# A change to a kernel

A Trainium2 kernel in raw Bass. Each change is traced through the code before it is run; then its result is given, and at the end why.

## The inputs

From the reference program:

~~~python
D_MODEL = 1024
BATCH = 1
SEQ = 256
DEPTH = 1
DEC_BATCH = 8
DEC_SEQ = 4
PAST_LEN = 2048
PAGE_SIZE = 128
CHUNK = 128
A_GROUPS = 8
A_WIDTH = D_MODEL
A_GROUP_DIM = A_WIDTH // A_GROUPS
CONV_CH = D_MODEL
CONV_WIDTH = 31
N_EXPERTS = 32
TOP_K = 4
D_EXPERT = D_MODEL
SWIGLU_LIMIT = 7.0
SWIGLU_ALPHA = 1.702
EXPERT_BLOCK = 128
EPS = 1e-5
PROJ_COLS = 2 * A_WIDTH + 2 * CONV_CH + 2 * D_MODEL
kernel_name = "gated_chunk_gmlp_conformer_moe_step"
_drawn_inputs = setup_inputs
def setup_inputs(seed: int = 0) -> dict:
    key = jax.random.key(seed)
    ks = iter(jax.random.split(key, 40))
    def nrm(shape, scale):
        return jax.random.normal(next(ks), shape, jnp.float32) * scale
    L, D, E, F = DEPTH, D_MODEL, N_EXPERTS, D_EXPERT
    return {
        "x_prompt": nrm((BATCH, SEQ, D), 1.0),
        "x_sample": nrm((DEC_BATCH, DEC_SEQ, D), 1.0),
        "cache_conv": nrm((L, DEC_BATCH, CONV_WIDTH - 1, CONV_CH), 0.5),
        "norm_mix_g": 1.0 + nrm((L, D), 0.02),
        "w_in": nrm((L, D, PROJ_COLS), D ** -0.5),
        "ln_v_g": 1.0 + nrm((L, A_WIDTH), 0.02),
        "ln_v_b": nrm((L, A_WIDTH), 0.02),
        "w_spatial": nrm((L, A_GROUPS, CHUNK, CHUNK), CHUNK ** -0.5),
        "b_spatial": 1.0 + nrm((L, A_GROUPS, CHUNK), 0.02),
        "w_branch_a": nrm((L, A_WIDTH, D), A_WIDTH ** -0.5),
        "conv_w": nrm((L, CONV_WIDTH, CONV_CH), CONV_WIDTH ** -0.5),
        "conv_b": nrm((L, CONV_CH), 0.02),
        "ln_conv_g": 1.0 + nrm((L, CONV_CH), 0.02),
        "ln_conv_b": nrm((L, CONV_CH), 0.02),
        "w_branch_b": nrm((L, CONV_CH, D), CONV_CH ** -0.5),
        "b_branch_b": nrm((L, D), 0.02),
        "b_gate_a": nrm((L, D), 0.02),
        "b_gate_b": nrm((L, D), 0.02),
        "w_out": nrm((L, D, D), D ** -0.5),
        "norm_ffn_g": 1.0 + nrm((L, D), 0.02),
        "w_router": nrm((L, D, E), D ** -0.5),
        "b_router": nrm((L, E), 0.01),
        "w_up": nrm((L, E, D, 2 * F), D ** -0.5),
        "b_up": nrm((L, E, 2 * F), 0.02),
        "w_down": nrm((L, E, F, D), F ** -0.5),
        "b_down": nrm((L, E, D), 0.02),
        "norm_final_g": 1.0 + nrm((D,), 0.02),
    }
def setup_inputs(seed=0):
    import zlib
    import numpy as np
    out = dict(_drawn_inputs(seed))
    spreads = {}
    factors = {'b_gate_a': 3.257, 'b_up': 5.465, 'b_down': 6.231, 'norm_final_g': 2.784}
    for name, (base, spread) in spreads.items():
        noise = np.random.default_rng([zlib.crc32(name.encode()), seed]).standard_normal(out[name].shape)
        drawn = base * np.exp(spread * noise) if base else spread * noise
        out[name] = __import__('jax').numpy.asarray(drawn.astype(out[name].dtype))
    for name, factor in factors.items():
        out[name] = (out[name] * factor).astype(out[name].dtype)
    return out
~~~

## The kernel

This version passes the check below. Parts that the changes do not touch are left out, as marked.

~~~python
import concourse.bass as bass
from concourse import mybir
from contextlib import ExitStack
F32 = mybir.dt.float32
I32 = mybir.dt.int32
ALU = mybir.AluOpType
ACT = mybir.ActivationFunctionType
AX = mybir.AxisListType
P = 128
D = 1024
KC = D // P
SEQ = 256
DB, DS = 8, 4
NS = DB * DS
T = SEQ + NS
NT = 3
ROWS = [P, P, NS]
W = 31
HIST = W - 1
SEG = HIST + DS
CB = HIST + SEQ + DB * SEG
G = 8
NE = 32
TOPK = 4
BLK = NE
QN = P // BLK
MAX_ROUNDS = -(-T // BLK)
MAX_ITEMS = NE + (T * TOPK) // BLK
COLUMN_MAX = MAX_ROUNDS * NE - 1
ROUND_BITS = 15 * NE
SLOTS = 12
SLOT = 2048
UP_SLOTS = 8
DOWN_SLOTS = SLOTS - UP_SLOTS
MIX_BLOCKS = 36
FILLS = MIX_BLOCKS // SLOTS
EPS = 1e-5
LIMIT = 7.0
ALPHA = 1.702
ABSENT = 4096.0
SENTINEL = 3.0e38
def token_slices(tt):
    return slice(tt * P, tt * P + ROWS[tt])
# ... lines 44 to 58 left out
def hybrid_layer(nc, a, out):
    with ExitStack() as ctx:
        def sb(name, shape, dt=F32):
            return ctx.enter_context(nc.sbuf_tensor(name, shape, dt))
        def sem(name):
            return ctx.enter_context(nc.semaphore(name))
# ... lines 65 to 81 left out
        WT = sb("WT", [P, G, P])
        WS = sb("WS", [NS, G, NS])
# ... lines 84 to 90 left out
        eps_col = sb("eps_col", [P, 1])
        glu_tail = sb("glu_tail", [P, KC, NS])
        ss = sb("ss", [P, 16])
# ... lines 94 to 104 left out
        def view(t, c):
            return t[:, :].rearrange("p (c t) -> p c t", c=c)
# ... lines 107 to 123 left out
        regs = {"big": big, "R1": R1, "R2": R2, "R4": R4}
        def carve(region, n, rows=P):
            lo = pos[region]
            pos[region] = lo + n
            assert pos[region] <= regs[region].shape[1]
            return regs[region][0:rows, lo:lo + n]
# ... lines 130 to 134 left out
        sel = carve("R1", NT * BLK).rearrange("p (t j) -> p t j", t=NT)
        comb = carve("R1", NT * P).rearrange("p (t q j) -> p t q j", t=NT, q=QN)
        lg = carve("R1", NT * NE).rearrange("p (t e) -> p t e", t=NT)
        combT = carve("R2", 2 * P + NS)
# ... lines 139 to 151 left out
        banks = ctx.enter_context(nc.psum_tensor("banks", [P, 8, 512], F32))
        bank = [banks[:, i, :] for i in range(8)]
        UP, TB, XB, DN = bank[0:4]
        low, high = banks[:, 0:4, :], banks[:, 4:8, :]
        row_out = (high[:, :, 0:256], high[:, :, 256:512])
        tail_out = (high[:, :, 0:256], low[:, :, 0:256])
        Y0 = bank[4]
# ... lines 159 to 162 left out
        xq_in = sem("xq_in")
        bdown_in, fing_in = sem("bdown_in"), sem("fing_in")
        stored, v_stored, st_stored = sem("stored"), sem("v_stored"), sem("st_stored")
        old_rows_stored = sem("old_rows_stored")
# ... lines 167 to 196 left out
        rank_ready, gT_ready, items_known = sem("rank_ready"), sem("gT_ready"), sem("items_known")
        sel_ready, gathered, rows_ready = sem("sel_ready"), sem("gathered"), sem("rows_ready")
        rows_turned, xT_ready = sem("rows_turned"), sem("xT_ready")
        raw_ready, raw_turned, biased = sem("raw_ready"), sem("raw_turned"), sem("biased")
        g1_ready, u1_ready, sig_ready, gs_ready, act_ready = (
            sem(n) for n in ("g1_ready", "u1_ready", "sig_ready", "gs_ready", "act_ready"))
        comb_ready, combT_turned, combT_ready = sem("comb_ready"), sem("combT_turned"), sem("combT_ready")
        out_ready, combined, y_added = (
            sem(n) for n in ("out_ready", "combined", "y_added"))
        squared3, y_ready = sem("squared3"), sem("y_ready")
        dve_step, act_step = sem("dve_step"), sem("act_step")
        NORM_MIX, GATE_A, GATE_B, B_B, CONV_B, LNC_G, LNC_B, NORM_FFN = range(8)
        vec_names = ["norm_mix_g", "b_gate_a", "b_gate_b", "b_branch_b", "conv_b", "ln_conv_g",
                     "ln_conv_b", "norm_ffn_g"]
        def col(v, c):
            return cols[:, v, c:c + 1]
        def make_link(eng, s):
            n = [0]
            def link(ins, base=None):
                n[0] += 1
                ins.then_inc(s, 1)
                eng.wait_ge(s, n[0] if base is None else base + n[0])
            link.count = n
            return link
        def mix_block_used(n):
            if n < 8:
                return c_proj, 2 * n + 2
            if n < 24:
                return proj, 2 * (n - 8) + 2
            if n < 32:
                return (yb_ready, ya_ready)[(n - 24) // 4], 2 * (n % 4) + 2
            return mo_ready, 5
        dev_inv = prod[:].rearrange("p b t k -> p (b t k)")[:, 0:T]
        def root(dst, src, scale, done=rooted):
            nc.scalar.activation(dst, src, ACT.Sqrt, bias=eps_col[0:src.shape[0], :], scale=scale
                                 ).then_inc(done, 1)
        def load_root_table():
            nc.scalar.activation(ss[:, 15:16], eps_col[:], ACT.Sqrt, bias=eps_col[:], scale=1.0)
        def copy_v(act, c):
            b = bank[4 + c % 2]
            act.wait_ge(v_transposed, c + 1)
            nc.scalar.copy(stage[:, 0:2, c * P:(c + 1) * P], b[:, 0:2 * P].rearrange("p (t d) -> p t d", t=2)
                           ).then_inc(v_rows, 1)
            nc.scalar.copy(stage[0:NS, 2, c * P:(c + 1) * P], b[0:NS, 2 * P:3 * P]).then_inc(v_rows, 1)
        def add_output(dve, rows, tt):
            dst = xt[:, tt, :].rearrange("p (q n) -> p q n", q=QN)
            nc.vector.tensor_tensor(dst, dst, rows, ALU.add).then_inc(y_added, 1)
        def add_quarters(dve, rows):
            nc.vector.tensor_tensor(xq[:], xq[:], rows, ALU.add).then_inc(y_added, 1)
        def turn_v(pe, tr, c):
            pe.wait_ge(act_evac, c + 1)
            if c >= 2:
                pe.wait_ge(v_rows, 2 * (c - 1))
            for tt in range(NT):
                ins = tr(bank[4 + c % 2][0:ROWS[tt], tt * P:(tt + 1) * P], tmpc[:, c % 2, token_slices(tt)])
            ins.then_inc(v_transposed, 1)
        block = ctx.enter_context(nc.Block())
        @block.sync
        def _(sp):
            def load(dst, src, done):
                sp.dma_start(dst, src).then_inc(done, 16)
            def load_block(n):
                if n >= SLOTS:
                    sp.wait_ge(*mix_block_used(n - SLOTS))
                load(ring[:, n % SLOTS, :].rearrange("p (k n) -> p k n", k=KC if n < 32 else 2),
                     mix_block_source(n, a["w_in"], a["w_branch_a"], a["w_branch_b"], a["w_out"]),
                     slot_full[n % SLOTS])
# ... lines 264 to 282 left out
            for n in range(8, SLOTS):
                load_block(n)
            for q in range(QN):
                load(xq[q * NS:(q + 1) * NS, :], a["x_sample"].rearrange("b t d -> (b t) d")[:, q * 256:(q + 1) * 256],
                     xq_in)
# ... lines 288 to 292 left out
            def load_slot(e, k):
                if k < UP_SLOTS:
                    src = a["w_up"][0, bass.ds(e, 1), k * P:(k + 1) * P, :].rearrange("e p n -> (e p) n")
                    dst = ring[:, k, :]
                else:
                    j = k - UP_SLOTS
                    src = a["w_down"][0, bass.ds(e, 1), j * 256:(j + 1) * 256, :].rearrange(
                        "e (h p) n -> p (e h) n", p=P)
                    dst = ring[:, k, :].rearrange("p (h n) -> p h n", h=2)
                sp.dma_start(dst, src).then_inc(slot_full[k], 16)
# ... lines 303 to 306 left out
            with sp.Fori(1, NE) as e:
                before = sp.value_load(items_before[0:1, bass.ds(e - 1, 1)], min_val=0, max_val=MAX_ITEMS)
                for k in range(UP_SLOTS):
                    sp.wait_ge(up_used, before * UP_SLOTS + (k + 1))
                    load_slot(e, k)
                for j in range(DOWN_SLOTS):
                    sp.wait_ge(down_used, before * DOWN_SLOTS + (j + 1))
                    load_slot(e, UP_SLOTS + j)
            for tt in range(NT):
                sp.wait_ge(y_ready, tt + 1)
                if tt < 2:
                    sp.dma_start(out["y_prompt"][0, tt * P:(tt + 1) * P, :], xt[:, tt, :]).then_inc(stored, 16)
                else:
                    for q in range(QN):
                        sp.dma_start(out["y_sample"].rearrange("b t d -> (b t) d")[:, q * 256:(q + 1) * 256],
                                     xq[q * NS:(q + 1) * NS, :]).then_inc(stored, 16)
            sp.wait_ge(stored, 16 * (2 + QN))
            sp.wait_ge(old_rows_stored, 16)
            sp.wait_ge(v_stored, 16)
            sp.wait_ge(st_stored, 16 * (1 + DB))
        @block.gpsimd
        def _(pool):
# ... lines 329 to 333 left out
            nc.gpsimd.memset(bmask[:], 1.0).then_inc(const_step, 1)
            nc.gpsimd.memset(eps_col[:], EPS).then_inc(const_ready, 1)
            nc.gpsimd.iota(slot_ids[:], [[1, MAX_ROUNDS * BLK + BLK]], base=0, channel_multiplier=0,
                           allow_small_or_imprecise_dtypes=True).then_inc(const_step, 1)
# ... lines 338 to 378 left out
        def _(act):
            act.wait_ge(pads_zero, 1)
            for tt in range(NT):
                act.wait_ge(x_in[tt], 16)
                r = ROWS[tt]
                nc.scalar.activation(stage[0:r, tt, :], xs_rows if tt == 2 else xt[:, tt, :], ACT.Square,
                                     accum_out=ss[0:r, tt:tt + 1]).then_inc(squared, 1)
            act.wait_ge(const_ready, 4)
            act.wait_ge(squared, NT)
            root(ss[:, 4:4 + NT], ss[:, 0:NT], 1.0 / D)
            act.wait_ge(evac_early, 1)
            for c in range(KC):
                act.wait_ge(x_transposed, c + 1)
                nc.scalar.mul(hT[:, c, :], bank[c][:, 0:T], col(NORM_MIX, c)).then_inc(hT_ready, 1)
            for c in range(KC):
# ... lines 394 to 396 left out
                nc.scalar.activation(tmpc[:, c % 2, :], bank[4 * (c // 2 % 2) + 2 + c % 2][:, 0:T], ACT.Sigmoid)
                nc.scalar.copy(tmpv[:, c % 2, :], bank[4 * (c // 2 % 2) + c % 2][:, 0:T]).then_inc(gate_sig, 1)
            for n in range(4 * KC):
                kind, c = divmod(n, KC)
# ... lines 401 to 410 left out
                elif kind == 1:
# ... lines 412 to 416 left out
                    if c == 0:
                        for h in range(2):
                            act.wait_ge(st_transposed, 4 * (h + 1))
                            nc.scalar.copy(st_rows[0:HIST, 0, h * 512:(h + 1) * 512], bank[6][0:HIST, :]
                                           ).then_inc(st_ready, 1)
                        for h in range(2):
                            act.wait_ge(st_transposed, 8 + 4 * (h + 1))
                            nc.scalar.copy(st_rows[:, 1, h * 512:(h + 1) * 512], bank[7][0:NS, :]
                                           ).then_inc(st_ready, 1)
                        act.wait_ge(st_ready, 4)
# ... lines 427 to 430 left out
                elif kind == 2:
                    if c == 0:
                        act.wait_ge(st_stored, 16 * (1 + DB))
                    if c == 2:
                        act.wait_ge(v_stats, 1)
                        root(ss[:, 8:10], mv[:, 0:2, 1], 1.0)
                        root(ss[0:NS, 10:11], mv[0:NS, 2, 1:2], 1.0)
                        act.wait_ge(centered, 1)
                        nc.scalar.activation(sq, conv, ACT.Square).then_inc(sq_ready, 1)
# ... lines 440 to 454 left out
            def take_turned(tt, h):
                act.wait_ge(x2_transposed, 2 * tt + h + 1)
                nc.scalar.copy(hT[:, 4 * h:4 * h + 4, token_slices(tt)], bank[1 + h][:, :].rearrange("p (k t) -> p k t", k=4)
                               ).then_inc(h2T_ready, 1)
            def square_rows(tt):
                act.wait_ge(x2_ready, 2 * tt + 2)
                nc.scalar.activation(stage[:, tt, :], xt[:, tt, :], ACT.Square, accum_out=ss[:, tt:tt + 1]
                                     ).then_inc(squared2, 1)
                act.wait_ge(squared2, tt + 1)
                root(ss[:, 4 + tt:5 + tt], ss[:, tt:tt + 1], 1.0 / D, rooted2)
            act.wait_ge(ya_evac, 2 * KC)
            for q in range(QN):
                act.dma_start(out_sb[q * BLK:(q + 1) * BLK, :], a["b_down"][0, :, q * 256:(q + 1) * 256]
                              ).then_inc(bdown_in, 16)
            square_rows(0)
            take_turned(0, 0)
# ... lines 471 to 475 left out
            act.wait_ge(x2_ready, 5)
            nc.scalar.activation(stageq, xq[:], ACT.Square, accum_out=ss[:, 2:3]).then_inc(quarters_squared, 1)
            act.wait_ge(quarters_summed, 1)
            root(ss[:, 6:7], bank[0][:, 256:257], 1.0 / D, rooted2)
            act.wait_ge(inverted2, 3)
            nc.scalar.mul(stageq, xq[:], ss[:, 6:7]).then_inc(rows_kept, 1)
            act.wait_ge(shifted, 1)
            nc.scalar.activation(gates[:], gates[:], ACT.Exp).then_inc(exped, 1)
            act.dma_start(fing, a["norm_final_g"].rearrange("(l d) -> l d", l=1).to_broadcast([P, D])
                          ).then_inc(fing_in, 16)
            for q in range(QN):
                act.dma_start(fingq[q * NS:(q + 1) * NS, :],
                              a["norm_final_g"][q * 256:(q + 1) * 256].rearrange("(l d) -> l d", l=1).to_broadcast([NS, 256])
                              ).then_inc(fing_in, 16)
            def take_rows(i):
                act.wait_ge(gathered, i + 1)
                nc.scalar.copy(xg, XB[:, 0:256]).then_inc(rows_ready, 1)
            def take_raw(i):
                act.wait_ge(up_used, i * UP_SLOTS + UP_SLOTS)
                nc.scalar.copy(raw, UP[:, :]).then_inc(raw_ready, 1)
            def finish(i):
                act.wait_ge(g1_ready, i + 1)
                nc.scalar.activation(sg.rearrange("p (c t) -> p c t", c=4), lin.rearrange("p (c t) -> p c t", c=4)[:, :, 0:64],
                                     ACT.Sigmoid, scale=ALPHA).then_inc(sig_ready, 1)
                act.wait_ge(combT_turned, i + 1)
                nc.scalar.copy(combT, TB[:, 0:T]).then_inc(combT_ready, 1)
                act.wait_ge(down_used, i * DOWN_SLOTS + DOWN_SLOTS)
                nc.scalar.copy(out_sb, DN[:, 0:256]).then_inc(out_ready, 1)
            take_rows(0)
            act.wait_ge(gT_ready, 1)
            nc.scalar.copy(combT, TB[:, 0:T]).then_inc(combT_ready, 1)
            act.wait_ge(items_known, 1)
            bodies = act.value_load(n_bodies[0:1, 0:1], min_val=NE - 1, max_val=MAX_ITEMS - 1)
            with act.Fori(0, bodies) as i:
                nc.scalar.activation(ss[:, 15:16], eps_col[:], ACT.Sigmoid)
                take_raw(i)
                take_rows(i + 1)
                finish(i)
            take_raw(bodies)
            finish(bodies)
            load_root_table()
            for tt in range(2):
                act.wait_ge(y_added, bodies * NT + (NT + tt + 1))
                nc.scalar.activation(stage[:, tt, :], xt[:, tt, :], ACT.Square, accum_out=ss[:, tt:tt + 1]
                                     ).then_inc(squared3, 1)
                act.wait_ge(squared3, tt + 1)
                root(ss[:, 4 + tt:5 + tt], ss[:, tt:tt + 1], 1.0 / D, rooted2)
            act.wait_ge(y_added, bodies * NT + (NT + 3))
            nc.scalar.activation(stageq, xq[:], ACT.Square, accum_out=ss[:, 2:3]).then_inc(quarters_squared, 1)
            act.wait_ge(quarters_summed, 2)
            root(ss[:, 6:7], UP[:, 0:1], 1.0 / D, rooted2)
        @block.vector
        def _(dve):
            link = make_link(dve, dve_step)
            V = nc.vector
            V.memset(ss[:], 1.0).then_inc(pads_zero, 1)
            dve.wait_ge(const_ready, 4)
            V.tensor_copy(rep4[:], ident[0:DS, 0:DS].unsqueeze(1).to_broadcast([DS, DB, DS])
                          ).then_inc(ws_raw, 1)
            V.tensor_copy(below_q[:], below[0:NS, 0:NS].unsqueeze(1).to_broadcast([NS, QN, NS])).then_inc(row_mask, 1)
            V.tensor_reduce(same_row[:, 0, :], ident[:].rearrange("p (q t) -> p t q", q=QN), AX.X, ALU.add
                            ).then_inc(row_mask, 1)
            dve.wait_ge(row_mask, 2)
            V.tensor_copy(same_row[:, 1:QN, :], same_row[:, 0:1, :].to_broadcast([P, QN - 1, NS])).then_inc(row_mask, 1)
            dve.wait_ge(pe_early, 1)
            V.tensor_copy(cols[:].rearrange("p v c -> p (v c)"), bank[7][:, 0:8 * KC]).then_inc(evac_early, 1)
            dve.wait_ge(rooted, 1)
            link(V.reciprocal(ss[:, 4:4 + NT], ss[:, 4:4 + NT]))
            for tt in range(NT):
                r = ROWS[tt]
                V.tensor_scalar(stage[0:r, tt, :], xs_rows if tt == 2 else xt[:, tt, :], ss[0:r, 4 + tt:5 + tt], None,
                                ALU.mult).then_inc(xs_ready, 1)
            dve.wait_ge(pe_early, 2)
# ... lines 549 to 564 left out
            def select(column):
                rank0 = column & ROUND_BITS
                expert = column & (NE - 1)
                for tt in range(NT):
                    ins = V.tensor_scalar(sel[:, tt, :], slot_ids[:, bass.ds(rank0, BLK)],
                                          rankm[:, tt, bass.ds(expert, 1)], None, ALU.is_equal)
                ins.then_inc(sel_ready, 1)
            def select_weighted(column):
                rank0 = column & ROUND_BITS
                expert = column & (NE - 1)
                for tt in range(NT):
                    ins = V.tensor_scalar(comb[:, tt], slot_ids[:, bass.ds(rank0, BLK)].unsqueeze(1).to_broadcast([P, QN, BLK]),
                                          rankm[:, tt, bass.ds(expert, 1)], gates[:, tt, bass.ds(expert, 1)],
                                          ALU.is_equal, ALU.mult)
                ins.then_inc(comb_ready, 1)
            def take_x(i):
                dve.wait_ge(rows_turned, i + 1)
                V.tensor_tensor(xT, XB[:, 256:512].rearrange("p (k t) -> p k t", k=KC),
                                cols[:, NORM_FFN, :].unsqueeze(2).to_broadcast([P, KC, BLK]), ALU.mult
                                ).then_inc(xT_ready, 1)
# ... lines 585 to 597 left out
            def convolve_sample(tiles):
                for c in tiles:
                    dve.wait_ge(prod_ready, DS * (c + 1))
                    tail = conv[:, c, SEQ:T]
                    V.tensor_reduce(tail, prod[:].rearrange("p b t k -> p (b t) k"), AX.X, ALU.add
                                    ).then_inc(prod_used, 1)
                    dve.wait_ge(prod_used, c + 1)
                    V.tensor_scalar(tail, tail, col(CONV_B, c), None, ALU.add).then_inc(conv_done, 1)
# ... lines 606 to 624 left out
            dve.wait_ge(rooted, 3)
            link(V.reciprocal(ss[:, 8:10], ss[:, 8:10]))
            link(V.reciprocal(ss[0:NS, 10:11], ss[0:NS, 10:11]))
            dve.wait_ge(lnv_in, 48)
            for tt in range(NT):
                r = ROWS[tt]
                row = stage[0:r, tt, :]
                link(V.tensor_scalar(row, row, mv[0:r, tt, 0:1], ss[0:r, 8 + tt:9 + tt], ALU.subtract, ALU.mult))
                link(V.tensor_tensor(row, row, lnv_g[0:r], ALU.mult))
                V.tensor_tensor(row, row, lnv_b[0:r], ALU.add).then_inc(v_normed, 1)
# ... lines 635 to 669 left out
            def add_mixed(tt, h):
                dve.wait_ge(mo_ready, 2 * tt + h + 1)
                dst = xt[:, tt, h * 512:(h + 1) * 512]
                V.tensor_tensor(dst, dst, bank[4 + 2 * tt + h][:, :], ALU.add).then_inc(x2_ready, 1)
            def keep_rows(tt):
                dve.wait_ge(rooted2, tt + 1)
                col2 = ss[:, 4 + tt:5 + tt]
                V.reciprocal(col2, col2).then_inc(inverted2, 1)
                dve.wait_ge(inverted2, tt + 1)
                if tt < 2:
                    V.tensor_scalar(stage[:, tt, :], xt[:, tt, :], col2, None, ALU.mult).then_inc(rows_kept, 1)
            def route(tt):
                r = ROWS[tt]
                dve.wait_ge(logits_ready, tt + 1)
                link(V.scalar_tensor_tensor(lx[0:r, tt, 0:NE], bank[(4, 6, 5)[tt]][0:r, 0:NE], ss[0:r, 4 + tt:5 + tt],
                                            br[0:r], ALU.mult, ALU.add))
                link(V.max(top8[0:r, tt, :], lx[0:r, tt, 0:NE]))
                link(V.tensor_copy(want8[0:r, tt, 0:TOPK], top8[0:r, tt, 0:TOPK]))
                link(V.match_replace(lr[0:r, tt, :], want8[0:r, tt, :], lx[0:r, tt, :], -SENTINEL))
                link(V.tensor_tensor(mask[0:r, tt, :], lr[0:r, tt, 0:NE], lx[0:r, tt, 0:NE], ALU.not_equal))
                V.tensor_scalar(rankm[0:r, tt, :], mask[0:r, tt, :], ABSENT, -ABSENT, ALU.mult, ALU.add
                                ).then_inc(routed, 1)
            def select_first(tt):
                V.tensor_scalar(sel[:, tt, :], slot_ids[:, 0:BLK], rankm[:, tt, 0:1], None, ALU.is_equal
                                ).then_inc(first_selected, 1)
# ... lines 695 to 700 left out
            keep_rows(1)
            dve.wait_ge(xq_in, 16 * QN)
            dve.wait_ge(mo_ready, 5)
            V.tensor_tensor(xq[:], xq[:], bank[0][:, 0:256], ALU.add).then_inc(x2_ready, 1)
            dve.wait_ge(x2_transposed, 5)
            V.tensor_copy(hT[:, :, SEQ:T].rearrange("p (q h) t -> p h q t", h=2),
                          bank[3][:, 0:256].rearrange("p (h q t) -> p h q t", h=2, q=QN)).then_inc(h2T_ready, 1)
            route(1)
            keep_rows(2)
# ... lines 710 to 722 left out
            link(V.tensor_tensor(gates[:], gates[:], mask[:], ALU.mult))
            link(V.tensor_reduce(ss[:, 12:12 + NT], gates[:], AX.X, ALU.add))
            link(V.reciprocal(ss[:, 12:12 + NT], ss[:, 12:12 + NT]))
            V.tensor_tensor(gates[:], gates[:], ss[:, 12:12 + NT].unsqueeze(2).to_broadcast([P, NT, NE]), ALU.mult
                            ).then_inc(gates_kept, 1)
            dve.wait_ge(gates_kept, 1)
            for tt in range(NT):
                ins = V.tensor_scalar(comb[:, tt], slot_ids[:, 0:BLK].unsqueeze(1).to_broadcast([P, QN, BLK]),
                                      rankm[:, tt, 0:1], gates[:, tt, 0:1], ALU.is_equal, ALU.mult)
            ins.then_inc(comb_ready, 1)
            dve.wait_ge(counted, 1)
            for r in range(1, MAX_ROUNDS):
                ins = V.tensor_scalar(need[:, r - 1, :], DN[:, 0:NE], float(BLK * r), None, ALU.is_gt)
            link(ins)
            link(V.tensor_reduce(ends_a, need.rearrange("p r e -> p e r"), AX.X, ALU.add))
            link(V.tensor_scalar(ends_a, ends_a, 1.0, None, ALU.add))
            src, dst, step_by = ends_a, ends_b, 1
            while step_by < NE:
                V.tensor_copy(dst[:, 0:step_by], src[:, 0:step_by])
                link(V.tensor_tensor(dst[:, step_by:NE], src[:, step_by:NE], src[:, 0:NE - step_by], ALU.add))
                src, dst, step_by = dst, src, 2 * step_by
            link(V.tensor_scalar(started, src, item_ids[:, 0:1], None, ALU.is_le))
            V.tensor_reduce(item_expert, started, AX.X, ALU.add)
            link(V.tensor_tensor(begins, src, started, ALU.mult))
            link(V.tensor_reduce(item_begin, begins, AX.X, ALU.max))
            link(V.tensor_scalar(item_column, item_ids[:, 0:1], item_begin, float(BLK), ALU.subtract, ALU.mult))
            link(V.tensor_tensor(item_column, item_column, item_expert, ALU.add))
            link(V.tensor_scalar(item_expert, item_ids[:, 0:1], src[:, NE - 1:NE], None, ALU.is_lt))
            V.tensor_tensor(item_column, item_column, item_expert, ALU.mult).then_inc(listed, 1)
            V.tensor_scalar(items_before[:], src[0:1, :], 1.0, None, ALU.subtract)
            V.tensor_scalar(n_bodies[:], src[0:1, NE - 1:NE], 1.0, None, ALU.subtract)
            dve.wait_ge(list_turned, 1)
            V.tensor_copy(items[:], DN[0:1, 0:P]).then_inc(items_known, 1)
            dve.wait_ge(items_known, 1)
            select(dve.value_load(items[0:1, 1:2], min_val=0, max_val=COLUMN_MAX))
            dve.wait_ge(combined, 1)
            add_output(dve, row_out[0], 0)
            bodies = dve.value_load(n_bodies[0:1, 0:1], min_val=NE - 1, max_val=MAX_ITEMS - 1)
            lin3 = lin.rearrange("p (c t) -> p c t", c=4)
            sg3, gs3 = (t.rearrange("p (c t) -> p c t", c=4) for t in (sg, gs))
            def activate(i, column):
                dve.wait_ge(raw_turned, i + 1)
                bias = bupT[:, bass.ds(column & (NE - 1), 1), :].rearrange("p e f -> p (e f)")
                V.tensor_tensor(lin.rearrange("p (f t) -> p f t", f=16), TB[:, :].rearrange("p (f t) -> p f t", f=16),
                                bias.unsqueeze(2).to_broadcast([P, 16, BLK]), ALU.add).then_inc(biased, 1)
                dve.wait_ge(biased, i + 1)
                V.tensor_scalar(lin3[:, :, 0:64], lin3[:, :, 0:64], LIMIT, None, ALU.min).then_inc(g1_ready, 1)
            def swish(i):
                V.tensor_scalar(lin3[:, :, 64:P], lin3[:, :, 64:P], LIMIT, -LIMIT, ALU.min, ALU.max).then_inc(u1_ready, 1)
                dve.wait_ge(g1_ready, i + 1)
                dve.wait_ge(sig_ready, i + 1)
                V.tensor_tensor(gs3, lin3[:, :, 0:64], sg3, ALU.mult).then_inc(gs_ready, 1)
                dve.wait_ge(u1_ready, i + 1)
                dve.wait_ge(gs_ready, i + 1)
                V.scalar_tensor_tensor(actT.rearrange("p c q t -> p c (q t)"), lin3[:, :, 64:P], 1.0, gs3, ALU.add, ALU.mult
                                       ).then_inc(act_ready, 1)
            def add_before(i, tt):
                dve.wait_ge(combined, i * NT + (tt + 1))
                add_output(dve, row_out[tt], tt) if tt < 2 else add_quarters(dve, XB[:, 0:256])
            with dve.Fori(0, bodies) as i:
                column, column1, column2 = (
                    dve.value_load(items[0:1, bass.ds(i + n, 1)], min_val=0, max_val=COLUMN_MAX) for n in range(3))
                activate(i, column)
                take_x(i + 1)
                swish(i)
                add_before(i, 2)
                dve.wait_ge(combT_turned, i + 1)
                select_weighted(column1)
                dve.wait_ge(gathered, i + 2)
                select(column2)
                add_before(i, 1)
                dve.wait_ge(combined, i * NT + (NT + 1))
                add_output(dve, row_out[0], 0)
            activate(bodies, dve.value_load(items[0:1, bass.ds(bodies, 1)], min_val=0, max_val=COLUMN_MAX))
            swish(bodies)
            add_before(bodies, 2)
            add_before(bodies, 1)
            def scale_rows(tt):
                dve.wait_ge(rooted2, NT + 1 + tt)
                V.reciprocal(ss[:, 4 + tt:5 + tt], ss[:, 4 + tt:5 + tt]).then_inc(inverted3, 1)
                dve.wait_ge(inverted3, 1 + tt)
                dst, g = (xq[:], fingq) if tt == 2 else (xt[:, tt, :], fing)
                V.scalar_tensor_tensor(dst, dst, ss[:, 4 + tt:5 + tt], g, ALU.mult, ALU.mult).then_inc(y_ready, 1)
            dve.wait_ge(fing_in, 16 * (1 + QN))
            for tt in range(NT):
                dve.wait_ge(combined, bodies * NT + (NT + tt + 1))
                add_output(dve, tail_out[tt], tt) if tt < 2 else add_quarters(dve, Y0[:, 256:512])
                if tt >= 1:
                    scale_rows(tt - 1)
            scale_rows(NT - 1)
        @block.tensor
        def _(pe):
            mm = nc.tensor.matmul
            def tr(dst, src):
                n = src.shape[0]
                return nc.tensor.transpose(dst, src, ident[0:n, 0:n])
            pe.wait_ge(const_ready, 4)
# ... lines 820 to 828 left out
            def sum_quarters(dst):
                mm(dst, same_row[:].rearrange("p q t -> p (q t)"), ss[:, 2:3], start=True, stop=True
                   ).then_inc(quarters_summed, 1)
            def gather():
                for tt in range(2):
                    gather_prompt(tt)
                gather_sample()
            def gather_prompt(tt):
                for q in range(QN):
                    mm(XB[q * BLK:(q + 1) * BLK, 0:256], sel[:, tt, :], stage[:, tt, q * 256:(q + 1) * 256],
                       start=tt == 0, stop=False)
            def gather_sample():
                for q in range(QN):
                    row = slice(q * NS, (q + 1) * NS)
                    ins = mm(XB[row, 0:256], sel[row, 2, :], stageq[row, :], start=False, stop=True)
                ins.then_inc(gathered, 1)
            def turn_rows(i):
                pe.wait_ge(rows_ready, i + 1)
                turned = XB[:, 256:512].rearrange("p (q h t) -> p h q t", q=QN, h=2)
                for h in range(2):
                    ins = tr(turned[:, h], xg[:, h * P:(h + 1) * P])
                ins.then_inc(rows_turned, 1)
            def combine(tt, rows):
                for q in range(QN):
                    ins = mm(rows[:, q, :],
                             combT[q * BLK:(q + 1) * BLK, tt * P:(tt + 1) * P],
                             out_sb[q * BLK:(q + 1) * BLK, :], start=True, stop=True)
                ins.then_inc(combined, 1)
            def combine_sample(dst):
                for q in range(QN):
                    row = slice(q * BLK, (q + 1) * BLK)
                    ins = mm(dst[row, :], combT[row, SEQ:T], out_sb[row, :], start=True, stop=True)
                ins.then_inc(combined, 1)
            def project(n, h, dst, src):
                w = ring[:, n % SLOTS, :].rearrange("p (k n) -> p k n", k=KC)
                if h == 0:
                    pe.wait_ge(slot_full[n % SLOTS], 16 * (n // SLOTS + 1))
                for k in range(KC):
                    ins = mm(dst[:, 0:T], w[:, k, h * P:(h + 1) * P], src[:, k, :], start=k == 0, stop=k == KC - 1)
                return ins
# ... lines 869 to 957 left out
            def wout(k):
                return ring[:, SLOTS - KC // 2 + k // 2, (k % 2) * D:(k % 2 + 1) * D]
            def mix_rows(tt, h):
                for k in range(KC):
                    if tt == 0 and h == 0:
                        pe.wait_ge(ya_evac, 2 * k + 2)
                        if k % 2 == 0:
                            pe.wait_ge(slot_full[SLOTS - KC // 2 + k // 2], 16 * FILLS)
                    ins = mm(bank[4 + 2 * tt + h][:, :], gaT[:, k, token_slices(tt)], wout(k)[:, h * 512:(h + 1) * 512],
                             start=k == 0, stop=k == KC - 1)
                ins.then_inc(mo_ready, 1)
            def mix_sample(ks):
                for k in ks:
                    for q in range(QN):
                        ins = mm(bank[0][q * NS:(q + 1) * NS, 0:256], gaT[:, k, SEQ:T], wout(k)[:, q * 256:(q + 1) * 256],
                                 start=k == 0, stop=k == KC - 1)
                return ins
            def turn_x2(tt, h):
                pe.wait_ge(x2_ready, 2 * tt + h + 1)
                if tt == 1:
                    pe.wait_ge(h2T_ready, h + 1)
                for k in range(4):
                    ins = tr(bank[1 + h][:, k * P:(k + 1) * P], xt[:, tt, h * 512 + k * P:h * 512 + (k + 1) * P])
                ins.then_inc(x2_transposed, 1)
            def logits(tt):
                for k in range(KC):
                    ins = mm(bank[(4, 6)[tt]][:, 0:NE], hT[:, k, token_slices(tt)], wr[:, k, :],
                             start=k == 0, stop=k == KC - 1)
                ins.then_inc(logits_ready, 1)
# ... lines 987 to 1024 left out
            mm(DN[:, 0:NE], ones[0:NS, :], mask[0:NS, 2, :], start=False, stop=True).then_inc(counted, 1)
            for tt in range(2):
                pe.wait_ge(first_selected, tt + 1)
                pe.wait_ge(rows_kept, tt + 1)
                gather_prompt(tt)
            pe.wait_ge(first_selected, 3)
            pe.wait_ge(rows_kept, 3)
            gather_sample()
            turn_rows(0)
            def up(k, fills):
                pe.wait_ge(slot_full[k], fills)
                for g in range(4):
                    ins = mm(UP[g * BLK:(g + 1) * BLK, :], xT[:, k, :], ring[:, k, g * 512:(g + 1) * 512],
                             start=k == 0, stop=k == UP_SLOTS - 1)
                ins.then_inc(up_used, 1)
            def down(j, fills):
                pe.wait_ge(slot_full[UP_SLOTS + j], fills)
                for h in range(2):
                    f = 2 * j + h
                    for q in range(QN):
                        ins = mm(DN[q * BLK:(q + 1) * BLK, 0:256], actT[:, f % 4, f // 4, :],
                                 ring[:, UP_SLOTS + j, h * D + q * 256:h * D + (q + 1) * 256],
                                 start=f == 0, stop=f == KC - 1)
                ins.then_inc(down_used, 1)
            def turn_raw(i):
                pe.wait_ge(raw_ready, i + 1)
                for c in range(4):
                    ins = tr(TB[:, c * P:(c + 1) * P], raw[:, c * P:(c + 1) * P])
                ins.then_inc(raw_turned, 1)
            def combine_before(i, rows):
                pe.wait_ge(rows_ready, rows)
                pe.wait_ge(y_added, i * NT + 1)
                combine(1, row_out[1])
                combine_sample(XB[:, 0:256])
            def turn_weights(i):
                pe.wait_ge(comb_ready, i + 1)
                pe.wait_ge(biased, i + 1)
                for tt in range(NT):
                    r = ROWS[tt]
                    ins = tr(TB[:, tt * P:tt * P + r], comb[0:r, tt].rearrange("p q j -> p (q j)"))
                ins.then_inc(combT_turned, 1)
            pe.wait_ge(xT_ready, 1)
            for k in range(UP_SLOTS):
                up(k, 16 * (FILLS + 1))
                if k == 4:
                    pe.wait_ge(gates_kept, 1)
                    for tt in range(NT):
                        r = ROWS[tt]
                        for q in range(QN):
                            ins = mm(TB[q * NE:(q + 1) * NE, tt * P:tt * P + r], gates[0:r, tt, :], ident[0:r, 0:r],
                                     start=True, stop=True)
                    ins.then_inc(gT_ready, 1)
                if k == 6:
                    pe.wait_ge(bdown_in, 16 * QN)
                    pe.wait_ge(combT_ready, 1)
                    combine(0, row_out[0])
            pe.wait_ge(listed, 1)
            tr(DN[0:1, 0:P], item_column).then_inc(list_turned, 1)
            pe.wait_ge(items_known, 1)
            bodies = pe.value_load(n_bodies[0:1, 0:1], min_val=NE - 1, max_val=MAX_ITEMS - 1)
            with pe.Fori(0, bodies) as i:
                here, after = (
                    (pe.value_load(items[0:1, bass.ds(i + n, 1)], min_val=0, max_val=COLUMN_MAX) & (NE - 1)) * 16
                    + 16 * (FILLS + 1) for n in range(2))
                pe.wait_ge(sel_ready, i + 1)
                gather()
                turn_raw(i)
                combine_before(i, i + 2)
                turn_rows(i + 1)
                turn_weights(i)
                pe.wait_ge(xT_ready, i + 2)
                for k in range(UP_SLOTS):
                    up(k, after)
                    if k == 1:
                        pe.wait_ge(act_ready, i + 1)
                    if 1 <= k <= DOWN_SLOTS:
                        down(k - 1, here)
                    if k == 6:
                        pe.wait_ge(combT_ready, i + 2)
                        pe.wait_ge(out_ready, i + 1)
                        pe.wait_ge(y_added, i * NT + NT)
                        combine(0, row_out[0])
            last = (pe.value_load(items[0:1, bass.ds(bodies, 1)], min_val=0, max_val=COLUMN_MAX) & (NE - 1)) * 16 \
                + 16 * (FILLS + 1)
            turn_raw(bodies)
            combine_before(bodies, bodies + 1)
            turn_weights(bodies)
            pe.wait_ge(act_ready, bodies + 1)
            for j in range(DOWN_SLOTS):
                down(j, last)
            pe.wait_ge(combT_ready, bodies + 2)
            pe.wait_ge(out_ready, bodies + 1)
            pe.wait_ge(y_added, bodies * NT + NT)
            for tt in range(2):
                combine(tt, tail_out[tt])
            pe.wait_ge(y_added, bodies * NT + (NT + 1))
            tr(Y0[:, 256:384], ident[:])
            combine_sample(Y0[:, 256:512])
            pe.wait_ge(quarters_squared, 2)
            pe.wait_ge(y_added, bodies * NT + (NT + 2))
            sum_quarters(UP[:, 0:1])
INPUTS = ["x_prompt", "x_sample", "cache_conv", "norm_mix_g", "w_in", "ln_v_g", "ln_v_b", "w_spatial", "b_spatial",
          "w_branch_a", "conv_w", "conv_b", "ln_conv_g", "ln_conv_b", "w_branch_b", "b_branch_b", "b_gate_a",
          "b_gate_b", "w_out", "norm_ffn_g", "w_router", "b_router", "w_up", "b_up", "w_down", "b_down",
          "norm_final_g"]
OUTPUTS = {"y_prompt": (1, SEQ, D), "y_sample": (DB, DS, D), "conv_state_prompt": (1, 1, HIST, D),
           "conv_state_sample": (1, DB, HIST, D), "chunk_v_sample": (1, DB, DS, D)}
def kernel(**inputs):
    import numpy as np
    import concourse.bacc as bacc
    from concourse.bass_utils import run_bass_kernel_spmd
    nc = bacc.Bacc("TRN2", target_bir_lowering=False, num_devices=1)
    arrays, a, out = {}, {}, {}
    for name in INPUTS:
        x = np.ascontiguousarray(inputs[name])
        arrays[f"in_{name}"] = x
        a[name] = nc.dram_tensor(f"in_{name}", x.shape, F32, kind="ExternalInput").ap()
    for name, shape in OUTPUTS.items():
        out[name] = nc.dram_tensor(f"out_{name}", shape, F32, kind="ExternalOutput").ap()
    hybrid_layer(nc, a, out)
    result = run_bass_kernel_spmd(nc, [arrays], core_ids=[0]).results[0]
    return tuple(result[f"out_{name}"] for name in OUTPUTS)
~~~

## The check

Each version is built for the chip and then run in the instruction-level simulator with its race detector on. The run must end, and the outputs must be finite and agree with the reference within bounds. A version can fail by a data race, a semaphore race, a deadlock, NaN or inf, wrong values, a read of memory that it has not written, or a refusal by the build. The simulator fills memory that was never written with NaN and refuses most reads of bytes that still belong to an earlier tile. The race detector takes semaphore waits and drains, with what follows from them, as order. Queue order serves between TensorE's matmuls and transposes, except in the row-tile case below; on another engine it does not order a compute instruction's write after an earlier compute instruction's read, whatever the distance. It also counts as data races, when nothing orders them, two engines on one PSUM bank and 32-partition quadrant, reads included; two matmuls from different row tiles of one tiling mode into one bank and quadrant; and two Pool instructions in which different Q7 cores both read or both write the same 16 partitions, the cores being counted from each operand's start partition. A wait on an engine's compute instruction covers its earlier compute instructions. Most reads of SBUF or PSUM bytes last written under another tensor's name are refused, padding included.

## Change 1, to the kernel above

~~~diff
--- before.py
+++ after.py
@@ -498,12 +498,15 @@
                 nc.scalar.activation(sg.rearrange("p (c t) -> p c t", c=4), lin.rearrange("p (c t) -> p c t", c=4)[:, :, 0:64],
                                      ACT.Sigmoid, scale=ALPHA).then_inc(sig_ready, 1)
                 act.wait_ge(combT_turned, i + 1)
+                act.wait_ge(combined, i * NT + NT)
                 nc.scalar.copy(combT, TB[:, 0:T]).then_inc(combT_ready, 1)
                 act.wait_ge(down_used, i * DOWN_SLOTS + DOWN_SLOTS)
                 nc.scalar.copy(out_sb, DN[:, 0:256]).then_inc(out_ready, 1)
             take_rows(0)
             act.wait_ge(gT_ready, 1)
             nc.scalar.copy(combT, TB[:, 0:T]).then_inc(combT_ready, 1)
+            act.wait_ge(bdown_in, 16 * QN)
+            nc.scalar.copy(ss[:, 14:15], eps_col[:]).then_inc(out_ready, 1)
             act.wait_ge(items_known, 1)
             bodies = act.value_load(n_bodies[0:1, 0:1], min_val=NE - 1, max_val=MAX_ITEMS - 1)
             with act.Fori(0, bodies) as i:
@@ -515,12 +518,12 @@
             finish(bodies)
             load_root_table()
             for tt in range(2):
-                act.wait_ge(y_added, bodies * NT + (NT + tt + 1))
+                act.wait_ge(y_added, bodies * NT + (NT + tt + 2))
                 nc.scalar.activation(stage[:, tt, :], xt[:, tt, :], ACT.Square, accum_out=ss[:, tt:tt + 1]
                                      ).then_inc(squared3, 1)
                 act.wait_ge(squared3, tt + 1)
                 root(ss[:, 4 + tt:5 + tt], ss[:, tt:tt + 1], 1.0 / D, rooted2)
-            act.wait_ge(y_added, bodies * NT + (NT + 3))
+            act.wait_ge(y_added, bodies * NT + (NT + 4))
             nc.scalar.activation(stageq, xq[:], ACT.Square, accum_out=ss[:, 2:3]).then_inc(quarters_squared, 1)
             act.wait_ge(quarters_summed, 2)
             root(ss[:, 6:7], UP[:, 0:1], 1.0 / D, rooted2)
@@ -755,8 +758,7 @@
             V.tensor_copy(items[:], DN[0:1, 0:P]).then_inc(items_known, 1)
             dve.wait_ge(items_known, 1)
             select(dve.value_load(items[0:1, 1:2], min_val=0, max_val=COLUMN_MAX))
-            dve.wait_ge(combined, 1)
-            add_output(dve, row_out[0], 0)
+            V.memset(ss[:, 13 + NT - 1:13 + NT], 0.0).then_inc(y_added, 1)
             bodies = dve.value_load(n_bodies[0:1, 0:1], min_val=NE - 1, max_val=MAX_ITEMS - 1)
             lin3 = lin.rearrange("p (c t) -> p c t", c=4)
             sg3, gs3 = (t.rearrange("p (c t) -> p c t", c=4) for t in (sg, gs))
@@ -777,11 +779,12 @@
                 V.scalar_tensor_tensor(actT.rearrange("p c q t -> p c (q t)"), lin3[:, :, 64:P], 1.0, gs3, ALU.add, ALU.mult
                                        ).then_inc(act_ready, 1)
             def add_before(i, tt):
-                dve.wait_ge(combined, i * NT + (tt + 1))
+                dve.wait_ge(combined, i * NT + (1, NT, 2)[tt])
                 add_output(dve, row_out[tt], tt) if tt < 2 else add_quarters(dve, XB[:, 0:256])
             with dve.Fori(0, bodies) as i:
                 column, column1, column2 = (
                     dve.value_load(items[0:1, bass.ds(i + n, 1)], min_val=0, max_val=COLUMN_MAX) for n in range(3))
+                add_before(i, 0)
                 activate(i, column)
                 take_x(i + 1)
                 swish(i)
@@ -791,8 +794,7 @@
                 dve.wait_ge(gathered, i + 2)
                 select(column2)
                 add_before(i, 1)
-                dve.wait_ge(combined, i * NT + (NT + 1))
-                add_output(dve, row_out[0], 0)
+            add_before(bodies, 0)
             activate(bodies, dve.value_load(items[0:1, bass.ds(bodies, 1)], min_val=0, max_val=COLUMN_MAX))
             swish(bodies)
             add_before(bodies, 2)
@@ -1046,16 +1048,18 @@
                                  ring[:, UP_SLOTS + j, h * D + q * 256:h * D + (q + 1) * 256],
                                  start=f == 0, stop=f == KC - 1)
                 ins.then_inc(down_used, 1)
-            def turn_raw(i):
+            def turn_raw(i, rows):
                 pe.wait_ge(raw_ready, i + 1)
                 for c in range(4):
+                    if c == 3:
+                        pe.wait_ge(rows_ready, rows)
                     ins = tr(TB[:, c * P:(c + 1) * P], raw[:, c * P:(c + 1) * P])
                 ins.then_inc(raw_turned, 1)
-            def combine_before(i, rows):
-                pe.wait_ge(rows_ready, rows)
+            def combine_first(i):
+                pe.wait_ge(combT_ready, i + 1)
+                pe.wait_ge(out_ready, i + 1)
                 pe.wait_ge(y_added, i * NT + 1)
-                combine(1, row_out[1])
-                combine_sample(XB[:, 0:256])
+                combine(0, row_out[0])
             def turn_weights(i):
                 pe.wait_ge(comb_ready, i + 1)
                 pe.wait_ge(biased, i + 1)
@@ -1074,10 +1078,6 @@
                             ins = mm(TB[q * NE:(q + 1) * NE, tt * P:tt * P + r], gates[0:r, tt, :], ident[0:r, 0:r],
                                      start=True, stop=True)
                     ins.then_inc(gT_ready, 1)
-                if k == 6:
-                    pe.wait_ge(bdown_in, 16 * QN)
-                    pe.wait_ge(combT_ready, 1)
-                    combine(0, row_out[0])
             pe.wait_ge(listed, 1)
             tr(DN[0:1, 0:P], item_column).then_inc(list_turned, 1)
             pe.wait_ge(items_known, 1)
@@ -1088,40 +1088,41 @@
                     + 16 * (FILLS + 1) for n in range(2))
                 pe.wait_ge(sel_ready, i + 1)
                 gather()
-                turn_raw(i)
-                combine_before(i, i + 2)
+                combine_first(i)
+                turn_raw(i, i + 2)
+                combine_sample(XB[:, 0:256])
                 turn_rows(i + 1)
                 turn_weights(i)
+                pe.wait_ge(y_added, i * NT + 2)
+                combine(1, row_out[1])
                 pe.wait_ge(xT_ready, i + 2)
                 for k in range(UP_SLOTS):
                     up(k, after)
-                    if k == 1:
+                    if k == UP_SLOTS - DOWN_SLOTS:
                         pe.wait_ge(act_ready, i + 1)
-                    if 1 <= k <= DOWN_SLOTS:
-                        down(k - 1, here)
-                    if k == 6:
-                        pe.wait_ge(combT_ready, i + 2)
-                        pe.wait_ge(out_ready, i + 1)
-                        pe.wait_ge(y_added, i * NT + NT)
-                        combine(0, row_out[0])
+                    if k >= UP_SLOTS - DOWN_SLOTS:
+                        down(k - (UP_SLOTS - DOWN_SLOTS), here)
             last = (pe.value_load(items[0:1, bass.ds(bodies, 1)], min_val=0, max_val=COLUMN_MAX) & (NE - 1)) * 16 \
                 + 16 * (FILLS + 1)
-            turn_raw(bodies)
-            combine_before(bodies, bodies + 1)
+            combine_first(bodies)
+            turn_raw(bodies, bodies + 1)
+            combine_sample(XB[:, 0:256])
             turn_weights(bodies)
+            pe.wait_ge(y_added, bodies * NT + 2)
+            combine(1, row_out[1])
             pe.wait_ge(act_ready, bodies + 1)
             for j in range(DOWN_SLOTS):
                 down(j, last)
             pe.wait_ge(combT_ready, bodies + 2)
-            pe.wait_ge(out_ready, bodies + 1)
-            pe.wait_ge(y_added, bodies * NT + NT)
+            pe.wait_ge(out_ready, bodies + 2)
+            pe.wait_ge(y_added, bodies * NT + (NT + 1))
             for tt in range(2):
                 combine(tt, tail_out[tt])
-            pe.wait_ge(y_added, bodies * NT + (NT + 1))
+            pe.wait_ge(y_added, bodies * NT + (NT + 2))
             tr(Y0[:, 256:384], ident[:])
             combine_sample(Y0[:, 256:512])
             pe.wait_ge(quarters_squared, 2)
-            pe.wait_ge(y_added, bodies * NT + (NT + 2))
+            pe.wait_ge(y_added, bodies * NT + (NT + 3))
             sum_quarters(UP[:, 0:1])
 INPUTS = ["x_prompt", "x_sample", "cache_conv", "norm_mix_g", "w_in", "ln_v_g", "ln_v_b", "w_spatial", "b_spatial",
           "w_branch_a", "conv_w", "conv_b", "ln_conv_g", "ln_conv_b", "w_branch_b", "b_branch_b", "b_gate_a",
~~~

### Trace

1. Hunks, in order.
- ACT `finish`: adds `wait_ge(combined, i*NT + NT)` before the `combT` copy.
- ACT pre-loop: waits `bdown_in` 64, copies `eps_col` into `ss[:, 14:15]`, increments `out_ready`.
- ACT tail: `y_added` waits rise by 1.
- DVE pre-loop: `wait_ge(combined, 1)` and `add_output` replaced by `V.memset(ss[:, 15:16], 0.0).then_inc(y_added, 1)` (13 + 3 - 1 = 15).
- DVE `add_before`: `combined` offsets become (1, 3, 2); tt 0 moves to the loop head and the tail.
- PE: `turn_raw` gains a `rows_ready` wait; `combine_first` replaces `combine_before`; the pre-loop `combine(0)` goes; the loop order becomes gather, combine 0, turn_raw, combine_sample, turn_rows, turn_weights, combine 1; `down` moves to k = 4..7; tail counts rise by 1.
- Banks: UP 0, TB 1, XB 2, DN 3, `row_out[0]` and `row_out[1]` both in banks 4 to 7.

2. New counts. `combined` in trip i: 3i+1 (tile 0), 3i+2 (sample), 3i+3 (tile 1); this matches `(1, NT, 2)[tt]`. `y_added`: memset gives 1; trip i gives 3i+2 (tt 0), 3i+3 (sample), 3i+4 (tt 1). `out_ready`: the dummy copy gives 1, `finish(i)` gives i+2. `combT_ready`: 1 before the loop, `finish(i)` gives i+2. With b = bodies, the tail additions give 3b+2 to 3b+4, then 3b+5, 3b+6, 3b+7, which are ACT's new waits `NT+tt+2` and `NT+4`. The arithmetic is consistent.

3. Can the loop deadlock? Trip 0 on PE: `gather` (gathered 2). `combine_first(0)` needs `combT_ready` 1, `out_ready` 1, `y_added` 1, all produced before the loops. `turn_raw(0, 2)` needs `raw_ready` 1 (`up_used` 8, pre-loop) and `rows_ready` 2 (`take_rows(1)`, gathered 2). `turn_weights(0)` needs `biased` 1: DVE does `add_before(0, 0)` (combined 1), then `activate` (raw_turned 1). `y_added` 2 is met, `combine(1)` gives combined 3, which releases ACT's new wait in `finish(0)`. `xT_ready` 2 comes from `take_x(1)`; `act_ready` 1 needs `sig_ready` 1, issued ahead of the new wait. `down_used` 4 lets ACT give `out_ready` 2. Trip 1 needs `y_added` 4: DVE `add_before(0, 1)` after combined 3, `combT_turned` 1, gathered 2; met. Trip 10 needs `y_added` 31 and 32, `out_ready` 11; same pattern. In the tail PE needs `y_added` 3b+1, 3b+2, 3b+4, 3b+5, 3b+6, each produced after the matching `combined` value. SP's `down_used` waits only come later in each trip; slot refills for `after` depend on the previous item's `up_used`, already complete. No cycle appears.

4. Banks 4 to 7. `combine(0)` of trip i waits `y_added` 3i+1, the previous read of `row_out[1]`. DVE reads `row_out[0]` after combined 3i+1; `combine(1)` waits `y_added` 3i+2, that read's completion. The tail `combine(0, tail_out[0])` waits 3b+4; `tr(Y0[:, 256:384])` waits 3b+5. These waits close the banks.

5. Bank XB. Does `combine_sample(XB[:, 0:256])` overwrite gathered rows early? `pe.wait_ge(rows_ready, rows)` at c == 3 precedes it and covers `take_rows(i+1)`. DVE reads: `take_x(i+1)` and `add_quarters` come after `rows_turned` i+2, the last PE write to the bank in that trip. The next `gather` waits `sel_ready` i+2, from `select(column2)`, which follows both reads on DVE and so covers them. In the tail, `combine_first(b)` waits `y_added` 3b+1, covering the last loop read of XB. Closed by those lines.

6. `combT`, `out_sb`, TB, DN. The `combT` write in `finish(i)` now waits combined 3i+3, the last reader. The `out_sb` write follows the same wait on ACT's queue. The first `out_sb` read waits `out_ready` 1, issued after `bdown_in` 64, so the DMA has landed. `turn_raw(i+1)` rewrites TB after `combT_ready` i+2 in `combine_first`; `down` of trip i+1 rewrites DN after `out_ready` i+2. `up(0)` rewrites UP after `raw_ready` i+1. All ordered.

7. The new memset on `ss[:, 15:16]`. Who else writes column 15? Among others ACT, first instruction of every trip: `nc.scalar.activation(ss[:, 15:16], eps_col[:], ACT.Sigmoid)`. Is the trip-0 write ordered with the memset?
- DVE order: `tensor_copy(items...)`.then_inc(`items_known`), `wait_ge(items_known, 1)`, `select`, then the memset.
- ACT's waits before trip 0: gathered 1, `gT_ready` 1, `bdown_in` 64, `items_known` 1. `items_known` comes from a DVE instruction earlier than the memset, so it does not cover it. `gT_ready` and gathered 1 come from PE before `list_turned`, earlier still. ACT's first `y_added`-derived order arrives through `finish(0)`, after the Sigmoid write.
- The other direction: the Sigmoid carries no increment, and the memset's last wait is `items_known` 1, raised by DVE itself before ACT can enter its loop.
So two engines write the same 4 bytes on all 128 partitions with no wait path either way. The Trainium skill, page "Trainium Architecture — The Big Picture", says engines run in parallel and order only through semaphores, and that unsynchronised access to one memory is a hazard. `bodies` is at least 31, so trip 0 always runs. The value is a dummy, but the pair is an unordered write after write: a data race.

8. The new ACT copy into `ss[:, 14:15]`. Column 14 is part of `ss[:, 12:12 + NT]`, columns 12 to 14, written by the gate-sum reduce and reciprocal and read by the multiply that increments `gates_kept`. PE waits `gates_kept` 1 before the matmuls that raise `gT_ready`, and ACT waits `gT_ready` 1 before the copy. No printed line reads column 14 afterwards. `eps_col` was written before `const_ready` 4. Closed by `act.wait_ge(gT_ready, 1)`.

9. Removed waits. The pre-loop `bdown_in` and `combT_ready` waits are replaced in `combine_first` (step 6). DVE's `wait_ge(combined, 1)` returns as `add_before(0, 0)`. Row tiles on PE: `combine(0)` writes row tile q into bank 4+q; `combine_sample` writes row tile q into quadrant q of XB, so distinct tiles never share a bank and quadrant within one call. `gather_sample` and `combine_sample` use the same row tile for each XB quadrant. Consecutive combines into banks 4 to 7 keep tile q on bank 4+q.

10. Legality. A one-column fp32 memset on VectorE and an fp32 SBUF copy on ScalarE are ordinary operands; no allocation changes. Lines 987 to 1024 and other parts are left out, but both racing lines and every wait between `items_known` and them are printed.

11. Weighing. Counts, banks and buffers close; the one open pair is DVE's memset against ACT's trip-0 Sigmoid on `ss[:, 15:16]`, right after `items_known` reaches 1. No wait joins them on any schedule. The forecast is a data race reported there.

Verdict before the run: it fails with a data race (chance of passing: 4 in 100).

### Result

The version failed with a data race.

~~~text
RaceCondition: Single-core race (core 0)
WRITE(ss) without proper synchronization with prior op WRITE(ss) which is Activation instruction #128, but this WRITE is only synchronized with Activation instructions through #125.
Prior Instruction I-639 : ACT Activation out=[dt.float32@ss_set+15:[[16, 128], [1, 1]]] in=[dt.float32@eps_col_set:[[1, 128], [1, 1]], 0, 1, 0] func=ActivationFunctionType.Sigmoid 
Current Instruction I-1593 : DVE Memset out=[dt.float32@ss_set+15:[[16, 128], [1, 1]]] mode=Const constant=0  update:S[y_added]++1
~~~

## Trying a fix

Step 7 found it: current I-1593 is VectorE's `V.memset`, prior I-639 the trip-0 Sigmoid, both writing `ss+15`; ScalarE is covered only through #125, not #128. The memset needs a column that ScalarE never writes after `gates_kept`; column 13 is such a one.

~~~diff
--- before.py
+++ after.py
@@ -759,5 +759,5 @@
             dve.wait_ge(items_known, 1)
             select(dve.value_load(items[0:1, 1:2], min_val=0, max_val=COLUMN_MAX))
-            V.memset(ss[:, 13 + NT - 1:13 + NT], 0.0).then_inc(y_added, 1)
+            V.memset(ss[:, 13:14], 0.0).then_inc(y_added, 1)
             bodies = dve.value_load(n_bodies[0:1, 0:1], min_val=NE - 1, max_val=MAX_ITEMS - 1)
             lin3 = lin.rearrange("p (c t) -> p c t", c=4)
~~~

Column 13 was last written by the linked gate-sum reciprocal and last read by the multiply that `dve.wait_ge(gates_kept, 1)` covers. ScalarE's dummy copy takes column 14 and its Sigmoid column 15, so the bytes are disjoint. No count changes. The remaining risk is a hidden second fault in the reordered PSUM work, or an unprinted access to column 13; the recounted waits make both unlikely. Chance of passing: 88 in 100.

The patched version passed the check.

The run confirms that the check's race is gone and shows no second fault; the patched version was not run on a chip. The patch cures the fault for the check by giving the memset separate bytes. It adds no wait and gives up nothing of the change. "The memset needs a column" is too narrow: a wait path between the two writes would also serve. The one-line patch was tested alone.

## Why change 1 failed

The deciding rule is the check's: writes from two engines to the same bytes need a semaphore path. The Trainium skill, "Trainium Architecture — The Big Picture", likewise calls unsynchronised access to one memory a hazard. Before the change, the Sigmoid's only printed VectorE rival was the opening `V.memset(ss[:], 1.0)`, ordered by `pads_zero`. No printed line reads column 15, so by the printed code a chip's outputs would not change; the objection is the checker's.

On a chip. Only the checker objects to this; by the code and the pages no harm to the result on a chip follows (not run).

The trace in hindsight. Step 7 decided it: it resolved the slice, found the rival write and showed no wait path in either direction. Step 10 noted that lines are left out; the finding did not rest on them. The patched version keeps the counts and waits of steps 2 to 6 and 9, so its run bears those closures out in the simulator only. It also keeps the column-14 copy of step 8, so the same run bears out the order through `gT_ready`.

To carry over. When a dummy write is added only to carry a semaphore increment, resolve its slice to a number and list all other reads and writes of that scratch column, its own engine's and dummy ones included. Each such pair needs a wait path or, on one engine, an explicit drain between the two, or the new write needs a column of its own.
